# A change to a kernel

A Trainium2 kernel in raw Bass. Each change is traced through the code before it is run; then its result is given, and at the end why.

## The inputs

From the reference program:

~~~python
D_MODEL = 1024
BATCH = 1
SEQ = 1024
DEPTH = 2
DEC_BATCH = 8
DEC_SEQ = 4
PAST_LEN = 4096
PAGE_SIZE = 128
N_HEADS = 8
NOPE_DIM = 64
ROPE_DIM = 32
V_DIM = 64
Q_LORA = 256
KV_LORA = 128
MLA_WIDTH = N_HEADS * V_DIM
GM_GROUPS = 8
GM_HEAD_DIM = 64
GM_WIDTH = GM_GROUPS * GM_HEAD_DIM
CHUNK = 128
IN_WIDTH = Q_LORA + KV_LORA + ROPE_DIM + 2 * GM_WIDTH
D_FF = 4 * D_MODEL
ROPE_THETA = 10000.0
EPS = 1e-6
Q_BLOCK = 128
ATTN_SCALE = (NOPE_DIM + ROPE_DIM) ** -0.5
NEG_INF = -1e30
kernel_name = "hybrid_mla_chunk_gmlp_decode_step"
_drawn_inputs = setup_inputs
def setup_inputs(seed: int = 0) -> dict:
    key = jax.random.key(seed)
    ks = jax.random.split(key, 24)
    n_pages = PAST_LEN // PAGE_SIZE
    n_phys = (DEC_BATCH * n_pages * 5) // 4
    f32 = jnp.float32
    def nrm(k, shape, scale=1.0):
        return jax.random.normal(k, shape, f32) * scale
    def gain(k, shape):
        return 1.0 + 0.1 * jax.random.normal(k, shape, f32)
    page_table = jax.random.permutation(ks[4], n_phys)[:DEC_BATCH * n_pages]
    page_table = page_table.reshape(DEC_BATCH, n_pages).astype(jnp.int32)
    return {
        "x_prompt": nrm(ks[0], (BATCH, SEQ, D_MODEL)),
        "x_sample": nrm(ks[1], (DEC_BATCH, DEC_SEQ, D_MODEL)),
        "cache_kv_latent": nrm(ks[2], (DEPTH, n_phys, PAGE_SIZE, KV_LORA)),
        "cache_k_rope": nrm(ks[3], (DEPTH, n_phys, PAGE_SIZE, ROPE_DIM)),
        "page_table": page_table,
        "norm_mix_pre": gain(ks[5], (DEPTH, D_MODEL)),
        "norm_mix_post": gain(ks[6], (DEPTH, D_MODEL)),
        "w_in": nrm(ks[7], (DEPTH, D_MODEL, IN_WIDTH), D_MODEL ** -0.5),
        "q_norm": gain(ks[8], (DEPTH, Q_LORA)),
        "w_uq": nrm(ks[9], (DEPTH, Q_LORA, N_HEADS, NOPE_DIM + ROPE_DIM), Q_LORA ** -0.5),
        "kv_norm": gain(ks[10], (DEPTH, KV_LORA)),
        "w_uk": nrm(ks[11], (DEPTH, KV_LORA, N_HEADS, NOPE_DIM), KV_LORA ** -0.5),
        "w_uv": nrm(ks[12], (DEPTH, KV_LORA, N_HEADS, V_DIM), KV_LORA ** -0.5),
        "v_norm": gain(ks[13], (DEPTH, GM_WIDTH)),
        "w_spatial": nrm(ks[14], (DEPTH, GM_GROUPS, CHUNK, CHUNK), CHUNK ** -0.5),
        "b_spatial": gain(ks[15], (DEPTH, GM_GROUPS, CHUNK)),
        "w_out": nrm(ks[16], (DEPTH, MLA_WIDTH + GM_WIDTH, D_MODEL), (MLA_WIDTH + GM_WIDTH) ** -0.5),
        "norm_ffn_pre": gain(ks[17], (DEPTH, D_MODEL)),
        "norm_ffn_post": gain(ks[18], (DEPTH, D_MODEL)),
        "w_ff_up": nrm(ks[19], (DEPTH, D_MODEL, D_FF), D_MODEL ** -0.5),
        "w_ff_down": nrm(ks[20], (DEPTH, D_FF, D_MODEL), D_FF ** -0.5),
    }
def setup_inputs(seed=0):
    import zlib
    import numpy as np
    out = dict(_drawn_inputs(seed))
    spreads = {}
    factors = {'cache_k_rope': 4.425, 'q_norm': 5.904}
    for name, (base, spread) in spreads.items():
        noise = np.random.default_rng([zlib.crc32(name.encode()), seed]).standard_normal(out[name].shape)
        drawn = base * np.exp(spread * noise) if base else spread * noise
        out[name] = __import__('jax').numpy.asarray(drawn.astype(out[name].dtype))
    for name, factor in factors.items():
        out[name] = (out[name] * factor).astype(out[name].dtype)
    return out
~~~

## The kernel

This version passes the check below. Parts that the changes do not touch are left out, as marked.

~~~python
from contextlib import ExitStack
import numpy as np
import concourse.bass as bass
from concourse import mybir
F32 = mybir.dt.float32
F32R = mybir.dt.float32r
I32 = mybir.dt.int32
ALU = mybir.AluOpType
ACT = mybir.ActivationFunctionType
AX = mybir.AxisListType
P = 128
D = 1024
# ... lines 13 to 45 left out
QUADS, QB = DB // 4, 4
CHUNKS = PAST // 512
STEPS = QUADS * CHUNKS
# ... lines 49 to 52 left out
JOBS = [(u, j) for u in range(PAIRS) for j in ([0, 7, 1, 6, 2, 5, 3, 4] if u < PAIRS - 1 else [4, 3, 5, 2, 6, 1, 7, 0])]
HALVES = 2 * len(JOBS)
K_AT = {18: (2, 0), 22: (2, 1), 34: (3, 0), 38: (3, 1)}
def ring_table():
    order = []
    for i in range(HALVES):
        ph, c = i % 4, i // 4
        big = JOBS[i // 2][1] >= 4
        order.append((("p", i, 0), "act"))
        if ph == 0 and c > 0:
            order.append((("x", c - 1), "act"))
        if ph == 2 and c % CHUNKS == 0:
# ... lines 65 to 67 left out
        if ph == 0:
            order += [(("d", c, 0), "act"), (("d", c, 1), "act")]
        if ph == 1:
            order += [(("d", c, 2), "dve"), (("d", c, 3), "act")]
        if ph == 2:
            if i in K_AT:
                order.append((("k",) + K_AT[i], "act" if K_AT[i][1] == 0 else "dve"))
        if ph == 3:
            if c == STEPS - 1:
# ... lines 77 to 88 left out
    def __init__(self, sem, per_layer, credit=0):
        self.sem, self.per, self.credit = sem, per_layer, credit
# ... lines 91 to 93 left out
    def value(self, s, more=0):
        v = self.layer * s.per + (s.credit + self.k.get(s, 0) + more)
        for i, steps in self.base:
            if s in steps:
                v = v + i * steps[s]
        return v
# ... lines 100 to 105 left out
        self.at = dict(self.k)
# ... lines 107 to 115 left out
def build(nc, xT, wst, gains, pre, wuq, wuk, wuv, wsp, bsp, cache_c, cache_k, pages, consts,
          yT, o_cp, o_kp, o_cs, o_ks, o_vs, x_spill):
    with ExitStack() as ctx:
# ... lines 119 to 157 left out
        stat = sb("stat", [P, 64])
        marks = sb("marks", [P, QUADS * CHUNKS + 1])
        krows = sb("krows", [P, STEPS], I32)
# ... lines 161 to 187 left out
        ptd = cnf[:, 512:1024].rearrange("p (r n) -> p r n", r=4)
        oacc = [zf[:, 9856:9984], cnf[:, 1024:1152]]
        olat = [cnf[:, 1152:1280], zf[:, 0:128]]
        cks = [f.rearrange("p (b r c) -> p b r c", b=QB, r=4)
# ... lines 192 to 198 left out
        psum = ctx.enter_context(nc.psum_tensor("psum", [P, 8, 512], F32))
        ps = [psum[:, i, :] for i in range(8)]
        S = {}
# ... lines 202 to 279 left out
        o_new = count("o_new", len(JOBS))
        cache_in = [count(f"cache_in{i}", 16 * 4 * QB * len(range(i, STEPS, CBUFS))) for i in range(CBUFS)]
        rope_in = [count(f"rope_in{i}", 16 * len(range(i, STEPS, CBUFS))) for i in range(CBUFS)]
        rk_new = count("rk_new", STEPS)
        ds_full = count("ds_full", STEPS + QUADS)
        dmax = count("dmax", STEPS + QUADS)
        dexp = count("dexp", STEPS + QUADS)
        do_full = count("do_full", STEPS + QUADS)
        do_free = count("do_free", STEPS + QUADS)
        on_new = count("on_new", QUADS)
# ... lines 290 to 316 left out
        def ring_bank(key):
            return ps[4 + RING_AT[key] % 2]
# ... lines 319 to 323 left out
        def val_bank(kb):
            return ps[(4, 5, 1, 3)[kb % 4]][:, :]
        def key_bank(u, h):
            return ps[(0, 2, 4, 5)[2 * u + h]]
# ... lines 328 to 333 left out
        def _(sp):
# ... lines 335 to 341 left out
            for l in range(DEPTH):
                at = Pos(l)
                def gather(c):
                    s = c % CBUFS
                    for b in range(QB):
# ... lines 347 to 349 left out
                        for r, page in enumerate(names):
                            own = slice(32 * r, 32 * r + 32)
                            sp.dma_start(cks[s][own, b].rearrange("p r c -> p (r c)"),
# ... lines 353 to 434 left out
                for c in range(1, STEPS):
# ... lines 436 to 438 left out
                last_raw = [c for c in range(STEPS) if c % CBUFS == 1][-1]
# ... lines 440 to 489 left out
        def _(pool):
# ... lines 491 to 495 left out
            for l in range(DEPTH):
                at = Pos(l)
                def split_tile(s, loads=1):
# ... lines 499 to 502 left out
                    pool.tensor_tensor(wh[:, s, :], raw[:, s, :], ones[:, 0:1].to_broadcast([P, TW]), ALU.mult)
                    pool.drain()
# ... lines 505 to 513 left out
                def gate(t):
# ... lines 515 to 518 left out
                    pool.tensor_tensor(uu, uu, gt[:, t % 2, :, 0:w], ALU.mult).then_inc(gated.sem, 1)
# ... lines 520 to 540 left out
                for c in range(STEPS):
# ... lines 542 to 548 left out
                pool.tensor_tensor(zw[:, 0, 0:TW], raw[:, 0, :], ones[:, 0:1].to_broadcast([P, TW]), ALU.mult)
                pool.drain()
# ... lines 551 to 559 left out
        def _(act):
# ... lines 561 to 570 left out
            def mean_bank(n):
                return ps[6 + n % 2][:, 0:GW]
# ... lines 573 to 578 left out
            def roots(n, r):
                for g in range(NG):
                    logs(g, n, r)
                act.drain()
                act.activation(r[:, :], r[:, :], ACT.Exp, scale=-0.5).then_inc(root_full.sem, 1)
                at.step(root_full)
            def root_of(g):
                logs(g, D, rinv)
                act.drain()
# ... lines 588 to 628 left out
            act.drain()
# ... lines 630 to 634 left out
            for l in range(DEPTH):
# ... lines 636 to 650 left out
                def take_v(t):
# ... lines 652 to 655 left out
                    act.activation(vn[0:m, t % 2, :], ps[6][0:m, :], ACT.Copy).then_inc(vt_free.sem, 1)
# ... lines 657 to 665 left out
                def take_cn(n):
                    act.wait_ge(ct_full.sem, at.value(ct_full, n + 1))
                    src = ps[6 if n == 1 else 7][:, 0:480].rearrange("p (t n) -> p t n", t=3)
# ... lines 669 to 674 left out
                act.activation(wkc, ps[7][:, :], ACT.Copy).then_inc(wkc_new.sem, 1)
# ... lines 676 to 700 left out
                def take_o(k):
                    u, j = JOBS[k]
                    act.wait_ge(o_full.sem, at.value(o_full, k + 1))
                    act.activation(hh[:, u, tok(j)], ps[6][:, 0:P], ACT.Copy).then_inc(o_hi.sem, 1)
# ... lines 705 to 713 left out
                def new_exp(quad):
                    act.wait_ge(dmax.sem, at.value(dmax, quad * (CHUNKS + 1) + 1))
                    act.activation(pd[:, 0:NS], ps[7][:, 0:NS], ACT.Exp, bias=stat[:, 10:11],
                                   accum_out=stat[:, 14:15]).then_inc(dexp.sem, 1)
                def new_pt(quad):
                    turned(("n", quad))
                    act.activation(ptd[0:NS, 0, :], ring_bank(("n", quad))[0:NS, 0:P], ACT.Copy).then_inc(t_act.sem, 1)
                def step_exp(c):
# ... lines 722 to 725 left out
                    act.activation(pd, ps[7][:, :], ACT.Exp, bias=stat[:, 10 + s:11 + s],
                                   accum_out=stat[:, 14 + s:15 + s]).then_inc(dexp.sem, 1)
                def step_pt(c):
                    turned(("x", c))
                    act.activation(ptd, ring_bank(("x", c)).rearrange("p (r n) -> p r n", r=4),
# ... lines 731 to 738 left out
                act.activation(qd.rearrange("p (x h t) -> p h x t", x=DB, h=HEADS),
                               ps[6][:, 0:256].rearrange("p (h x t) -> p h x t", h=HEADS, x=DB),
# ... lines 741 to 755 left out
                for i in range(HALVES):
                    k, ph, c = i // 2, i % 4, i // 4
# ... lines 758 to 762 left out
                    if ph == 2 and c % CHUNKS == 0:
# ... lines 764 to 766 left out
                    if ph == 0:
# ... lines 768 to 771 left out
                    if ph == 1:
# ... lines 773 to 777 left out
                    if ph == 3:
                        step_exp(c)
                        if c == STEPS - 1:
# ... lines 781 to 786 left out
                act.activation(olat[1], ps[7][:, 0:P], ACT.Copy).then_inc(ol_new.sem, 1)
                act.wait_ge(uv_full.sem, at.value(uv_full, 1))
                act.activation(hh[:, 0:4, SEQ:TOK], ps[6][:, 0:P].rearrange("p (u n) -> p u n", u=4),
# ... lines 790 to 825 left out
                def hidden():
                    for j in range(4):
# ... lines 828 to 831 left out
                        act.drain()
# ... lines 833 to 869 left out
        def _(dve):
            dve.memset(stat[:, 26:27], 0.0).then_inc(acc_free.sem, 2)
            dve.memset(stat[:, 27:28], 0.0).then_inc(sq_free.sem, 2)
            def scale_next(gain):
                for u in range(2):
                    by = gain.rearrange("p (k o) -> p k o", o=1).to_broadcast([P, KD, P])
                    w = nxt[u].rearrange("p (k n) -> p k n", k=KD)
                    dve.tensor_tensor(w, w, by, ALU.mult).then_inc(nxt_new.sem, 1)
            dve.wait_ge(pre_in.sem, Pos(0).value(pre_in))
            for half in range(2):
                dve.wait_ge(nxt_in.sem if half else s_half, 32)
                for u in range(2):
                    by = gpre[:, 4 * half:4 * half + 4].rearrange("p (k o) -> p k o", o=1).to_broadcast([P, KD // 2, P])
                    w = nxt[u][:, TW // 2 * half:TW // 2 * half + TW // 2].rearrange("p (k n) -> p k n", k=KD // 2)
                    dve.tensor_tensor(w, w, by, ALU.mult).then_inc(nxt_new.sem, 1)
            for k in range(KD):
# ... lines 886 to 890 left out
                else:
                    dve.drain()
                    ins = dve.tensor_tensor(sacc[:, :], sacc[:, :], tmp[k % 2][:, :], ALU.add)
                ins.then_inc(sq_free.sem, 1)
                if k == KD - 1:
                    dve.drain()
                    dve.memset(stat[:, 24:25], 0.0).then_inc(sum_full.sem, 1)
            for k in range(KD):
                dve.wait_ge(hh_new.sem, k + 1)
                dve.scalar_tensor_tensor(out=hl[:, k, :], in0=x[:, k, :], scalar=gpre[:, k:k + 1],
                                         in1=hh[:, k, :].bitcast(F32), op0=ALU.mult,
                                         op1=ALU.subtract).then_inc(hl_new.sem, 1)
            dve.wait_ge(s_first, 144)
            for l in range(DEPTH):
                at = Pos(l)
                def accumulate(k):
                    sl = (at.layer * SQ_TILES + at.k.get(sq_full, 0)) % 2
                    at.step(sq_full)
                    if k:
                        dve.drain()
# ... lines 911 to 914 left out
                    else:
                        ins = dve.tensor_tensor(sacc[:, :], sacc[:, :], tmp[sl][:, :], ALU.add)
# ... lines 917 to 923 left out
                def finish_sums():
                    dve.drain()
# ... lines 926 to 930 left out
                def after_f(g, pairs):
                    for _ in range(pairs):
# ... lines 933 to 935 left out
                        for u in range(2):
                            dve.drain()
                            ins = dve.tensor_tensor(sacc[:, cols(g)], sacc[:, cols(g)], two[:, u, :], ALU.add)
                        ins.then_inc(fsq_free.sem, 1)
                    finish_sums()
                def low_h(ks, gain):
                    for k in ks:
                        at.step(hh_new)
                        dve.wait_ge(hh_new.sem, at.value(hh_new))
                        dve.scalar_tensor_tensor(out=hl[:, k, :], in0=x[:, k, :], scalar=gain[:, k:k + 1],
                                                 in1=hh[:, k, :].bitcast(F32), op0=ALU.mult,
                                                 op1=ALU.subtract).then_inc(hl_new.sem, 1)
                        at.step(hl_new)
                def new_x(g, p, xin, gain):
# ... lines 950 to 952 left out
                    dve.tensor_tensor(two, two, by_group(rinv, g, 2), ALU.mult)
                    dve.drain()
                    for k in (2 * p, 2 * p + 1):
                        dve.scalar_tensor_tensor(out=x[:, k, cols(g)], in0=z[:, k, cols(g)],
                                                 scalar=gn[:, gain + k:gain + k + 1], in1=xin[:, k, cols(g)],
                                                 op0=ALU.mult, op1=ALU.add).then_inc(x_new.sem, 1)
# ... lines 959 to 967 left out
                dve.tensor_scalar(stat[:, 28:30], gn[:, G_Q:G_Q + 2], SCALE, None, ALU.mult)
                dve.wait_ge(root_full.sem, at.value(root_full))
                def take_z(*units):
                    for u in units:
# ... lines 972 to 974 left out
                        dve.tensor_tensor(groups(z[:, u, :]), acc(u), groups(rinv[:, :]),
                                          ALU.mult).then_inc(acc_free.sem, 1)
                def norm_z(first, n, gain, done):
                    root()
                    for k in range(n):
                        ins = dve.scalar_tensor_tensor(out=z[:, first + k, :], in0=z[:, first + k, :],
                                                       scalar=gain[:, k:k + 1], in1=rin2,
                                                       op0=ALU.mult, op1=ALU.mult)
# ... lines 983 to 1000 left out
                dve.tensor_tensor(kr, z[32:64, Z_K, :], sin[32:64, :], ALU.mult)
                dve.tensor_tensor(z[0:32, Z_K, :], z[0:32, Z_K, :], cos[0:32, :], ALU.mult)
                dve.drain()
                dve.tensor_tensor(z[0:32, Z_K, :], z[0:32, Z_K, :], kr, ALU.add).then_inc(zn_done.sem, 1)
# ... lines 1005 to 1007 left out
                for g in range(GROUPS):
                    dve.tensor_tensor(ws[:, g, :], ws[:, g, :], tril, ALU.mult)
                for g in range(GROUPS):
                    ins = dve.tensor_tensor(wd[:, g, :], wd[:, g, :], cst[0:NS, C_WD - TOK:C_WD - TOK + NS], ALU.mult)
# ... lines 1012 to 1018 left out
                dve.drain()
                def take_q(t):
# ... lines 1021 to 1023 left out
                    else:
                        a = (t - 4) // 2
                        dve.tensor_tensor(groups(turned_q[a][t % 2]), acc(t), groups((cos, sin)[t % 2][:, :]),
                                          ALU.mult).then_inc(q_dve.sem, 1)
                def add_q(a):
                    dve.drain()
                    dve.tensor_tensor(turned_q[a][0], turned_q[a][0], turned_q[a][1], ALU.add).then_inc(qr_new.sem, 1)
                def bias(t):
# ... lines 1032 to 1035 left out
                    src = ps[7][:, 0:4 * w].rearrange("p (a i) -> p a i", a=4)
                    dst = gt[:, t % 2, :, 0:w]
                    if t < NB:
                        ins = dve.tensor_tensor(dst, src, bb, ALU.add)
                    else:
                        for b in range(DB):
                            own = slice(DT * b, DT * b + DT)
                            ins = dve.tensor_tensor(dst[:, :, own], src[:, :, own], bb[:, :, 0:DT], ALU.add)
# ... lines 1044 to 1051 left out
                if l == 0:
                    dve.wait_ge(s_rows, 16 * 16)
                    row = cst[:, C_ROW - TOK:C_ROW - TOK + 1]
                    for i in range(1, 4):
                        dve.tensor_scalar(row8[:, i:i + 1], row, 8.0 * i, -8.0, ALU.is_ge, ALU.mult)
                    dve.drain()
                    dve.tensor_tensor(row8[:, 0:1], row, row8[:, 1:2], ALU.add)
                    dve.drain()
                    dve.tensor_tensor(row8[:, 1:2], row8[:, 2:3], row8[:, 3:4], ALU.add)
                    dve.drain()
                    dve.tensor_tensor(row8[:, 0:1], row8[:, 0:1], row8[:, 1:2], ALU.add)
                    dve.drain()
                    dve.tensor_scalar(krows[:, :], krows[:, :], 8.0, row8[:, 0:1], ALU.mult, ALU.add).then_inc(rows_new.sem, 1)
                else:
                    dve.tensor_scalar(krows[:, :], krows[:, :], float(N_PHYS * 8), None, ALU.add).then_inc(rows_new.sem, 1)
# ... lines 1067 to 1086 left out
                        src = qs[e][NOPE:KQ, :, SEQ:TOK].rearrange("p u (q b t) -> p u q b t", q=QUADS, b=QB)
                        for b in range(QB):
                            dst = qrd[32 * b:32 * b + 32, :, 32 * b:32 * b + 32].rearrange(
                                "p q (u e t) -> p u q e t", u=4, e=2)
                            ins = dve.tensor_copy(dst[:, :, :, e, :], src[:, :, :, b, :])
                    ins.then_inc(qrd_new.sem, 1)
                def turned(key):
                    n = RING_AT[key]
                    assert RING[n][1] == "dve"
                    dve.wait_ge(t_full.sem, at.value(t_full, n + 1))
                def maxima(i):
                    j, e = JOBS[i // 2][1], i % 2
                    dve.wait_ge(s_full.sem, at.value(s_full, i + 1))
                    dve.tensor_reduce(stat[:, 32 + e:33 + e], s_of(e, j), AX.X, ALU.max,
                                      negate=True).then_inc(nmax.sem, 1)
                def normalise(i):
                    j, e = JOBS[i // 2][1], i % 2
                    dve.wait_ge(exped.sem, at.value(exped, i + 1))
                    dve.reciprocal(stat[:, 44 + e:45 + e], stat[:, 36 + e:37 + e])
                    dve.drain()
                    w = (j + 1) * P
                    dve.tensor_scalar(probs[e][:, 0:w], probs[e][:, 0:w], stat[:, 44 + e:45 + e], None,
                                      ALU.mult).then_inc(p_new.sem, 1)
                def take_o(k):
                    u, j = JOBS[k]
                    dve.wait_ge(o_hi.sem, at.value(o_hi, k + 1))
                    dve.tensor_tensor(hl[:, u, tok(j)], ps[6][:, 0:P], hh[:, u, tok(j)].bitcast(F32),
                                      ALU.subtract).then_inc(o_new.sem, 1)
                def take_pt(i):
                    n = JOBS[i // 2][1] - 3
                    turned(("p", i, 1))
                    dve.tensor_copy(pts[2 * (i % 2) + 1][:, 0:n, :],
                                    ring_bank(("p", i, 1))[:, 0:n * P].rearrange(
                                        "p (k n) -> p k n", k=n)).then_inc(t_dve.sem, 1)
                def take_keys(c, b):
                    turned(("d", c, b))
                    dve.tensor_copy(ctt[b], ring_bank(("d", c, b))).then_inc(t_dve.sem, 1)
                def take_ropes(c):
                    s = c % CBUFS
                    at.step(rope_in[s], 16)
                    dve.wait_ge(rope_in[s].sem, at.value(rope_in[s]))
                    dve.transpose(rtt.rearrange("p (t k h) -> p h t k", t=4, k=32), rks[s]).then_inc(rk_new.sem, 1)
                def more_keys(u):
                    turned(("k", u, 1))
                    bank = ring_bank(("k", u, 1))
                    dve.tensor_copy(keys[0:NOPE, 2 * (u % 2), 512:1024], bank[0:NOPE, :])
                    dve.tensor_copy(keys[0:NOPE, 2 * (u % 2) + 1, 512:1024], bank[NOPE:P, :]).then_inc(t_dve.sem, 1)
                def new_max(quad):
                    dve.wait_ge(ds_full.sem, at.value(ds_full, quad * (CHUNKS + 1) + 1))
                    dve.tensor_tensor(ps[7][:, 0:NS], ps[7][:, 0:NS],
                                      cst[:, C_NEW - TOK + NS * quad:C_NEW - TOK + NS * quad + NS], ALU.add)
                    dve.drain()
                    dve.tensor_reduce(stat[:, 10:11], ps[7][:, 0:NS], AX.X, ALU.max,
                                      negate=True).then_inc(dmax.sem, 1)
                def new_out(quad):
                    first = quad * (CHUNKS + 1) + 1
                    dve.wait_ge(dexp.sem, at.value(dexp, first))
                    dve.tensor_copy(stat[:, 23:24], stat[:, 14:15])
                    dve.wait_ge(do_full.sem, at.value(do_full, first))
                    dve.tensor_copy(oacc[quad], ps[6][:, 0:P]).then_inc(do_free.sem, 1)
                    dve.drain()
                def step_max(c):
                    s = (c % CHUNKS + 1) % 2
                    dve.wait_ge(ds_full.sem, at.value(ds_full, c + c // CHUNKS + 2))
                    dve.tensor_reduce(stat[:, 22:23], ps[7][:, :], AX.X, ALU.max, negate=True)
                    dve.drain()
                    dve.tensor_tensor(stat[:, 10 + s:11 + s], stat[:, 22:23], stat[:, 10 + 1 - s:11 + 1 - s],
                                      ALU.min).then_inc(dmax.sem, 1)
                def step_sum(c):
                    s = (c % CHUNKS + 1) % 2
                    dve.wait_ge(dexp.sem, at.value(dexp, c + c // CHUNKS + 2))
                    dve.scalar_tensor_tensor(out=stat[:, 23:24], in0=stat[:, 23:24], scalar=stat[:, 12 + s:13 + s],
                                             in1=stat[:, 14 + s:15 + s], op0=ALU.mult, op1=ALU.add)
                    dve.tensor_copy(stat[:, 6 + s:7 + s], stat[:, 12 + s:13 + s])
                    dve.drain()
                def step_out(c):
                    s = (c % CHUNKS + 1) % 2
# ... lines 1164 to 1175 stand in the diff
                take_key(0, 1)
                take_vals(1)
                take_vals(3)
                low_w(0, at.whole(w_hi, 1))
                paged_ropes()
                take_vals(5)
                low_w(1, at.whole(w_hi, 2))
                maxima(0)
                maxima(1)
                take_key(1, 0)
                take_key(1, 1)
                normalise(0)
                take_vals(7)
                for i in range(HALVES):
                    k, ph, c = i // 2, i % 4, i // 4
                    big = JOBS[k][1] >= 4
                    if i % 2 == 0 and k > 0:
                        take_o(k - 1)
                    if big:
# ... lines 1195 to 1200 stand in the diff
                        take_keys(c, 2)
                        if c == 0:
                            dve.wait_ge(outs.sem, at.value(outs, 64))
                            take_ropes(c)
                    if i + 2 < HALVES:
                        maxima(i + 2)
# ... lines 1207 to 1213 stand in the diff
                        step_max(c)
                        if c % CHUNKS == 0:
                            new_out(c // CHUNKS)
                    if i in K_AT and K_AT[i][1] == 1:
                        more_keys(K_AT[i][0])
                take_o(len(JOBS) - 1)
                step_sum(STEPS - 1)
                step_out(STEPS - 1)
                dve.wait_ge(uv_hi.sem, at.value(uv_hi, 1))
                dve.tensor_tensor(hl[:, 0:4, SEQ:TOK], ps[6][:, 0:P].rearrange("p (u n) -> p u n", u=4),
                                  hh[:, 0:4, SEQ:TOK].bitcast(F32), ALU.subtract).then_inc(uv_new.sem, 1)
                for m in range(UNITS_OUT - 2):
                    accumulate(m)
                    if m == 2:
                        at.step(nxt_in, 32)
                        dve.wait_ge(nxt_in.sem, at.value(nxt_in))
                        scale_next(gn[:, G_FFN_PRE:G_FFN_PRE + KD])
                at.step(acc_full, UNITS_OUT)
                post = (x, G_MIX_POST)
                after_f(0, 1)
                at.step(x_loaded, 16)
                dve.wait_ge(x_loaded.sem, at.value(x_loaded))
                new_x(0, 0, *post)
                new_x(0, 1, *post)
                after_f(1, 1)
                new_x(0, 2, *post)
                new_x(0, 3, *post)
                new_x(1, 0, *post)
                after_f(2, 1)
                for p in range(1, 4):
                    new_x(1, p, *post)
                for p in range(4):
                    new_x(2, p, *post)
                sums(KD)
                low_w(0, at.whole(w_hi, 3))
                low_h(range(EARLY), gn[:, G_FFN_PRE:G_FFN_PRE + KD])
                root()
                def block_of(first, last):
                    def low(j):
                        at.step(hid_h)
                        dve.wait_ge(hid_h.sem, at.value(hid_h))
                        dve.tensor_tensor(hidl[:, j, :], z[:, 10 + j % 2, :], hidh[:, j, :].bitcast(F32),
                                          ALU.subtract).then_inc(hid_l.sem, 1)
                        at.step(hid_l)
                    for j in range(4):
                        at.step(acc_full)
                        dve.wait_ge(acc_full.sem, at.value(acc_full))
                        dve.scalar_tensor_tensor(out=groups(z[:, 8 + j % 2, :]), in0=acc(j), scalar=0.0,
                                                 in1=groups(rinv[:, :]), op0=ALU.max,
                                                 op1=ALU.mult).then_inc(acc_free.sem, 1)
                        dve.drain()
                        dve.memset(stat[:, 25:26], 0.0).then_inc(act_new.sem, 1)
                        at.step(act_new)
                        if first and j == 1:
                            low_h(range(EARLY, KD), gn[:, G_FFN_PRE:G_FFN_PRE + KD])
                            low_w(1, at.whole(w_hi, 4))
                            dve.drain()
                        if j > 0:
                            low(j - 1)
                    low(3)
                    for m in range(UNITS_DOWN if not last else 4):
                        at.step(acc_full)
                        dve.wait_ge(acc_full.sem, at.value(acc_full))
                        if first:
                            ins = dve.tensor_copy(groups(z[:, m, :]), acc(m))
                        else:
                            ins = dve.tensor_tensor(groups(z[:, m, :]), acc(m), groups(z[:, m, :]), ALU.add)
                        ins.then_inc(acc_free.sem, 1)
                        if last and m:
                            accumulate(m - 1)
                    dve.drain()
                block_of(True, False)
                with dve.Fori(0, FB - 2) as i:
                    at.enter(i, {acc_full: 12, act_new: 4, hid_h: 4, hid_l: 4})
                    block_of(False, False)
                    at.leave(FB - 2)
                block_of(False, True)
                accumulate(3)
                def take_down(a, g):
# ... lines 1293 to 1298 left out
                    ins = dve.tensor_tensor(part, two_banks(2 * g + a), part, ALU.add)
# ... lines 1300 to 1336 left out
        def _(pe):
            pe.wait_ge(s_init, 2)
            pe.wait_ge(nxt_new.sem, 2)
            for k, units in [(k, (0, 1)) for k in range(KD - 2)] + [(k, (u,)) for u in range(2) for k in (KD - 2, KD - 1)]:
# ... lines 1341 to 1343 left out
                if k == 5:
                    pe.wait_ge(sum_full.sem, 1)
                    for g in range(NG):
                        if g == 2:
                            pe.wait_ge(mean_read.sem, 1)
                        pe.matmul(ps[6 + g % 2][:, 0:GW], ones[:, :], sacc[:, cols(g)],
# ... lines 1350 to 1357 left out
            for l in range(DEPTH):
# ... lines 1359 to 1395 left out
                def mean(g):
                    pe.wait_ge(mean_read.sem, at.value(mean_full, -1))
                    pe.matmul(ps[6 + at.value(mean_full) % 2][:, 0:GW], ones[:, :], sacc[:, cols(g)],
# ... lines 1399 to 1464 left out
                def turn_v(t):
# ... lines 1466 to 1468 left out
                    for i in range(4):
                        ins = pe.transpose(ps[6][0:m, i * P:(i + 1) * P], z[:, Z_V + i, tok(t)], ident)
                    ins.then_inc(vt_full.sem, 1)
                def mix(t):
# ... lines 1473 to 1479 left out
                    for g in range(GROUPS):
                        e, a = g % 2, g // 2
                        ins = pe.matmul(ps[7][64 * e:64 * e + 64, a * m:a * m + m], vn[0:m, t % 2, g * 64:g * 64 + 64],
# ... lines 1483 to 1488 left out
                def turn_c(n):
                    for t in range(3 * n, 3 * n + 3):
                        m = P if t < NB else NS
                        bank, o = ps[6 if n == 1 else 7], 160 * (t - 3 * n)
# ... lines 1493 to 1503 left out
                for h in range(HEADS):
                    ins = pe.transpose(ps[7][:, h * NOPE:h * NOPE + NOPE], wkt[:, h, :], ident[0:NOPE, 0:NOPE])
# ... lines 1506 to 1508 left out
                pe.wait_ge(ws_ready.sem, at.value(ws_ready))
                for t in range(NB + 1):
                    if t < NB:
                        turn_v(t + 1)
                    if 0 < t < UNITS_Q:
                        q_unit(t)
                    mix(t)
                pe.wait_ge(vt_free.sem, at.value(vt_free, NB + 1))
                for h in range(HEADS):
                    ins = pe.matmul(ps[6][:, NS * h:NS * h + NS], wkt[:, h, :], qs[h % 2][0:NOPE, h // 2, SEQ:TOK],
                                    start=True, stop=True)
                ins.then_inc(qa_full.sem, 1)
                pe.wait_ge(wv_in.sem, at.value(wv_in, 16))
                pe.wait_ge(q_dve.sem, at.value(q_dve, UNITS_Q))
                def evicted(n):
                    _, eng, done = RING[n]
                    if eng == "act":
                        pe.wait_ge(t_act.sem, at.value(t_act, done))
                    else:
                        pe.wait_ge(t_dve.sem, at.value(t_dve, done))
                def ring(key):
                    n = RING_AT[key]
                    if n >= 2:
                        evicted(n - 2)
                    return ring_bank(key)
                def scores(i, h):
                    u, j = JOBS[i // 2]
                    e = i % 2
                    if h == 0 and i >= 2:
                        pe.wait_ge(exped.sem, at.value(exped, i - 1))
                    if i in (32, 33, 48, 49):
                        evicted(RING_AT["k", u, h])
                    w = min(512, (j + 1) * P - 512 * h)
                    last = h == j // 4
                    ins = pe.matmul(ps[2 * e + h][:, 0:w], qs[e][0:KQ, u, tok(j)],
                                    keys[0:KQ, 2 * (u % 2) + e, 512 * h:512 * h + w], start=True, stop=not last)
                    if last:
                        pe.matmul(ps[2 * e + h][:, w - P:w], idr[:, :], trir[:, :], start=False,
                                  stop=True).then_inc(s_full.sem, 1)
                def turn_p(i, n):
                    j, e = JOBS[i // 2][1], i % 2
                    if n == 0:
                        pe.wait_ge(p_new.sem, at.value(p_new, i + 1))
                    bank = ring(("p", i, n))
                    for kb in range(4 * n, min(j + 1, 4 * n + 4)):
                        ins = pe.transpose(bank[:, (kb % 4) * P:(kb % 4 + 1) * P], probs[e][:, kb * P:(kb + 1) * P], ident)
                    ins.then_inc(t_full.sem, 1)
                def values(k):
                    u, j = JOBS[k]
                    for e in range(2):
                        evicted(RING_AT["p", 2 * k + e, 0])
                        if j >= 4:
                            evicted(RING_AT["p", 2 * k + e, 1])
                    pe.wait_ge(o_new.sem, at.value(o_new))
                    pe.wait_ge(do_free.sem, at.value(do_free))
                    for kb in range(j + 1):
                        for e in range(2):
                            ins = pe.matmul(ps[6][64 * e:64 * e + 64, 0:P],
                                            vals[:, kb, (2 * u + e) * VD:(2 * u + e) * VD + VD],
                                            pts[2 * e + kb // 4][:, kb % 4, :], start=(kb == 0), stop=(kb == j),
                                            skip_group_check=True, tile_position=(0, 64 * e))
                    ins.then_inc(o_full.sem, 1)
                    at.step(o_new)
                def rows_of(b):
                    return slice(32 * b, 32 * b + 32)
                def q_of(quad, b):
                    return qd[:, (quad * QB + b) * 32:(quad * QB + b) * 32 + 32]
                def turn_keys(c, b):
                    s = c % CBUFS
                    if b == 0:
                        at.step(cache_in[s], 64 * QB)
                        pe.wait_ge(cache_in[s].sem, at.value(cache_in[s]))
                    bank = ring(("d", c, b))
                    for r in range(4):
                        ins = pe.transpose(bank[:, r * P:(r + 1) * P], cks[s][:, b, r, :], ident)
                    ins.then_inc(t_full.sem, 1)
# ... lines 1585 to 1590 stand in the diff
                    for b in range(QB):
                        pe.matmul(ps[7][rows_of(b), :], q_of(quad, b), ctt[b], start=True, stop=False,
                                  skip_group_check=True, tile_position=(0, 32 * b))
                    pe.matmul(ps[7][:, :], qrd[:, quad, :], rtt, start=False, stop=True,
                              skip_group_check=True).then_inc(ds_full.sem, 1)
                def step_turn(c):
                    pe.wait_ge(dexp.sem, at.value(dexp, c + c // CHUNKS + 2))
                    bank = ring(("x", c))
                    for r in range(4):
                        ins = pe.transpose(bank[:, r * P:(r + 1) * P], pd[:, r * P:(r + 1) * P], ident)
                    ins.then_inc(t_full.sem, 1)
# ... lines 1602 to 1612 stand in the diff
                    at.step(do_free)
                def new_scores(quad):
                    if quad == 0:
                        pe.wait_ge(ct_free.sem, at.value(ct_free, 3))
                        pe.wait_ge(qrd_new.sem, at.value(qrd_new, 1))
                    if quad:
                        pe.wait_ge(dexp.sem, at.value(dexp, CHUNKS + 1))
                    for b in range(QB):
                        pe.matmul(ps[7][rows_of(b), 0:NS], q_of(quad, b), z[:, Z_C, SEQ:TOK], start=True, stop=False,
                                  skip_group_check=True, tile_position=(0, 32 * b))
                    pe.matmul(ps[7][:, 0:NS], qrd[:, quad, :], kn, start=False, stop=True,
                              skip_group_check=True).then_inc(ds_full.sem, 1)
                def new_turn(quad):
                    pe.wait_ge(dexp.sem, at.value(dexp, quad * (CHUNKS + 1) + 1))
                    bank = ring(("n", quad))
                    pe.transpose(bank[0:NS, 0:P], pd[:, 0:NS], ident).then_inc(t_full.sem, 1)
                def new_values(quad):
                    evicted(RING_AT["n", quad])
                    pe.wait_ge(o_new.sem, at.value(o_new))
                    pe.matmul(ps[6][:, 0:P], ptd[0:NS, 0, :], cn[0:NS, NB, 0:CL], start=True,
                              stop=True).then_inc(do_full.sem, 1)
                    at.step(do_free)
                def out_part(u, ks, gs=range(NG), first=4, last=3):
                    for k in ks:
                        ins = passes(wh[:, u, k * P:k * P + P], wl[:, u, k * P:k * P + P], hh, hl, u, k, gs,
                                     k == first, k == last)
                    return ins
                keys_of(0, 0, key_bank(0, 0)[:, :]).then_inc(k_full.sem, 1)
                keys_of(0, 1, key_bank(0, 1)[:, :]).then_inc(k_full.sem, 1)
                for kb in range(4):
                    vals_of(kb)
                pe.wait_ge(mix_free.sem, at.value(mix_free, NB + 1))
                turn_c(0)
                pe.wait_ge(qa_new.sem, at.value(qa_new, 1))
                turn_c(1)
                pe.wait_ge(v_act.sem, at.value(v_act, 1))
                vals_of(4)
                pe.wait_ge(v_dve.sem, at.value(v_dve, 1))
                vals_of(5)
                pe.wait_ge(k_act.sem, at.value(k_act, 2))
                pe.wait_ge(k_dve.sem, at.value(k_dve, 2))
                pe.wait_ge(kr_in.sem, at.value(kr_in, 16))
                pe.wait_ge(qr_in.sem, at.value(qr_in, 16 * HEADS))
                pe.wait_ge(s_rnd, 1)
                assert JOBS[0][1] < 4
                scores(0, 0)
                scores(1, 0)
                pe.wait_ge(v_act.sem, at.value(v_act, 3))
                keys_of(1, 0, key_bank(1, 0)[:, :]).then_inc(k_full.sem, 1)
                pe.wait_ge(v_dve.sem, at.value(v_dve, 3))
                keys_of(1, 1, key_bank(1, 1)[:, :]).then_inc(k_full.sem, 1)
                vals_of(6)
                vals_of(7)
                pe.wait_ge(ct_free.sem, at.value(ct_free, 1))
                turn_c(2)
                pe.wait_ge(k_act.sem, at.value(k_act, 4))
                pe.wait_ge(k_dve.sem, at.value(k_dve, 4))
                pe.wait_ge(v_act.sem, at.value(v_act, 4))
                pe.wait_ge(v_dve.sem, at.value(v_dve, 4))
                for i in range(HALVES):
                    k, ph, c = i // 2, i % 4, i // 4
                    big = JOBS[k][1] >= 4
# ... lines 1675 to 1680 stand in the diff
                        step_turn(c - 1)
                    if ph == 2 and c % CHUNKS == 0:
                        new_turn(c // CHUNKS)
                    if i + 2 < HALVES:
                        scores(i + 2, 0)
                    if big:
                        turn_p(i, 1)
                    if ph == 0:
                        turn_keys(c, 0)
                    if ph == 1:
                        turn_keys(c, 2)
                    if next_big:
# ... lines 1693 to 1700 stand in the diff
                        turn_keys(c, 3)
                    if ph == 2:
                        step_scores(c)
                        if c % CHUNKS == 0:
                            new_values(c // CHUNKS)
                    if i in K_AT:
                        u, h = K_AT[i]
                        keys_of(u, h, ring(("k", u, h))).then_inc(t_full.sem, 1)
                    if ph == 3:
                        if c == STEPS - 1:
                            take_tile()
                            at.step(acc_free)
                            pe.wait_ge(acc_free.sem, at.value(acc_free, -2))
                            pe.wait_ge(exped.sem, at.value(exped, HALVES))
                            pe.wait_ge(gate_l.sem, at.value(gate_l, NB + 1))
                            out_part(0, (4, 5, 6, 7))
                            step_turn(c)
                        if c == CHUNKS:
                            pe.wait_ge(on_new.sem, at.value(on_new, 1))
                            pe.transpose(ring(("f", 0))[:, 0:P], oacc[0], ident).then_inc(t_full.sem, 1)
                values(len(JOBS) - 1)
                take_tile()
                at.step(acc_free)
                pe.wait_ge(acc_free.sem, at.value(acc_free, -2))
                evicted(len(RING) - 2)
                evicted(len(RING) - 1)
                out_part(1, (4, 5))
                step_values(STEPS - 1)
                out_part(1, (6, 7))
                pe.wait_ge(on_new.sem, at.value(on_new, 2))
                pe.transpose(ps[7][:, 0:P], oacc[1], ident).then_inc(of_full.sem, 1)
                pe.wait_ge(o_new.sem, at.value(o_new))
                out_part(0, (0,), (0, 1))
                evicted(RING_AT["f", 0])
                pe.wait_ge(ol_new.sem, at.value(ol_new, 1))
                pe.wait_ge(do_free.sem, at.value(do_free))
                for quad in range(QUADS):
                    lat = olat[quad].rearrange("p (b h t) -> p h b t", b=QB, h=HEADS)
                    for h in range(HEADS):
                        o = NS * (h // 2) + 16 * quad
                        ins = pe.matmul(ps[6][64 * (h % 2):64 * (h % 2) + 64, o:o + 16], wv[:, h * VD:h * VD + VD],
                                        lat[:, h], start=True, stop=True, skip_group_check=True,
                                        tile_position=(0, 64 * (h % 2)))
                ins.then_inc(uv_full.sem, 1)
                out_part(1, (0,), (0, 1))
                pe.wait_ge(uv_new.sem, at.value(uv_new, 1))
                out_part(0, (0,), (2,))
                out_part(0, (1, 2, 3)).then_inc(acc_full.sem, 1)
                held[0] = 1
                out_part(1, (0,), (2,))
                out_part(1, (1, 2, 3)).then_inc(acc_full.sem, 1)
                at.step(acc_full, 2)
                held[0] = 1
                take_tile()
                at.step(acc_free)
                pe.wait_ge(acc_free.sem, at.value(acc_free, -2))
                for k in range(KD):
                    ins = passes(zw[:, 0, k * P:k * P + P], zw[:, 1, k * P:k * P + P], hh, hl, 0, k, range(NG),
                                 k == 0, k == KD - 1)
                ins.then_inc(acc_full.sem, 1)
                at.step(acc_full)
                held[0] = 1
                for m in range(3, UNITS_OUT - 2):
                    take_tile()
                    dense(m % 2, lambda k: k * P, KD, hh, hl, m % 2, True)
                for g in range(NG):
                    for u in range(2):
                        if g == 0:
                            take_tile()
                            at.step(acc_free)
                            pe.wait_ge(acc_free.sem, at.value(acc_free, -2))
                        if g >= 1 and u == 1:
                            mean_of(g - 1)
                        for k in range(KD):
                            ins = three(two_banks(g)[:, u, :], slot_w(u, k * P), k, hh, hl, g, k == 0, k == KD - 1)
                    if g < NG - 1:
# ... lines 1777 to 1926 left out
    ins = [nc.dram_tensor(k, v.shape, mybir.dt.from_np(v.dtype), kind="ExternalInput").ap() for k, v in arrays.items()]
# ... lines 1928 to 1938 left out
~~~

## The check

Each version is built for the chip and then run in the instruction-level simulator with its race detector on. The run must end, and the outputs must be finite and agree with the reference within bounds. A version can fail by a data race, a semaphore race, a deadlock, NaN or inf, wrong values, a read of memory that it has not written, or a refusal by the build. The simulator fills memory that was never written with NaN and refuses most reads of bytes that still belong to an earlier tile.

## Change 1, to the kernel above

~~~diff
--- before.py
+++ after.py
@@ -1164,12 +1164,13 @@
                     quad = c // CHUNKS
                     dve.wait_ge(do_full.sem, at.value(do_full, out_of_step(c)))
                     dve.scalar_tensor_tensor(out=oacc[quad], in0=oacc[quad], scalar=stat[:, 6 + s:7 + s],
-                                             in1=ps[6][:, 0:P], op0=ALU.mult, op1=ALU.add).then_inc(do_free.sem, 1)
+                                             in1=ps[7][:, 0:P], op0=ALU.mult, op1=ALU.add).then_inc(do_free.sem, 1)
                     dve.drain()
                     if c % CHUNKS == CHUNKS - 1:
                         dve.reciprocal(stat[:, 22:23], stat[:, 23:24])
                         dve.drain()
                         dve.tensor_scalar(oacc[quad], oacc[quad], stat[:, 22:23], None, ALU.mult).then_inc(on_new.sem, 1)
+                        dve.drain()
                 gate_low(NB)
                 dve.wait_ge(vs_out.sem, at.value(vs_out, 16))
                 take_key(0, 0)
@@ -1195,6 +1196,8 @@
                         take_pt(i)
                     if i + 1 < HALVES:
                         normalise(i + 1)
+                    if ph == 2 and c > 0:
+                        step_out(c - 1)
                     if ph == 0 and c > 0:
                         take_ropes(c)
                     if ph == 1:
@@ -1207,7 +1210,6 @@
                     if ph == 0:
                         if c > 0:
                             step_sum(c - 1)
-                            step_out(c - 1)
                         if c % CHUNKS == 0:
                             new_max(c // CHUNKS)
                     if ph == 2:
@@ -1585,6 +1587,7 @@
                 def step_scores(c):
                     quad = c // CHUNKS
                     pe.wait_ge(dexp.sem, at.value(dexp, c + quad + 1))
+                    pe.wait_ge(do_free.sem, at.value(do_free))
                     for b in range(QB):
                         evicted(RING_AT["d", c, b])
                     pe.wait_ge(rk_new.sem, at.value(rk_new, c + 1))
@@ -1602,11 +1605,12 @@
                 def step_values(c):
                     s = c % CBUFS
                     evicted(RING_AT["x", c])
-                    pe.wait_ge(o_new.sem, at.value(o_new))
+                    if c % CHUNKS == CHUNKS - 1 and c < STEPS - 1:
+                        pe.wait_ge(dexp.sem, at.value(dexp, (c // CHUNKS + 1) * (CHUNKS + 1) + 1))
                     pe.wait_ge(do_free.sem, at.value(do_free))
                     for r in range(4):
                         for b in range(QB):
-                            ins = pe.matmul(ps[6][rows_of(b), 0:P], ptd[:, r, rows_of(b)], cks[s][:, b, r, :],
+                            ins = pe.matmul(ps[7][rows_of(b), 0:P], ptd[:, r, rows_of(b)], cks[s][:, b, r, :],
                                             start=(r == 0), stop=(r == 3), skip_group_check=True,
                                             tile_position=(0, 32 * b))
                     ins.then_inc(do_full.sem, 1)
@@ -1675,6 +1679,8 @@
                     next_big = i + 2 < HALVES and JOBS[k + 1][1] >= 4
                     if ph == 2:
                         values(k - 1)
+                        if c > 0:
+                            step_values(c - 1)
                     turn_p(i, 0)
                     if ph == 0 and c > 0:
                         values(k - 1)
@@ -1693,8 +1699,6 @@
                         scores(i + 2, 1)
                     if ph == 0:
                         turn_keys(c, 1)
-                        if c > 0:
-                            step_values(c - 1)
                         if c % CHUNKS == 0:
                             new_scores(c // CHUNKS)
                     if ph == 1:
~~~

### Trace

1. Hunks, in order.
 - `step_out` reads `ps[7][:, 0:P]` instead of `ps[6]`, and a `dve.drain()` follows the final scaling of `oacc[quad]`.
 - DVE calls `step_out(c - 1)` at ph 2, after `normalise(i + 1)`. The call after `step_sum(c - 1)` at ph 0 is removed.
 - `step_scores` gains a wait on `do_free`.
 - `step_values` writes `ps[7]`, loses its `o_new` wait and gains a `dexp` wait for c = 7.
 - PE calls `step_values(c - 1)` at ph 2 after `values(k - 1)`. The ph 0 call is removed.

2. Sizes: CHUNKS = 4096/512 = 8, QUADS = 2, STEPS = 16, HALVES = 64. Each layer has 18 events on each of `ds_full`, `dexp`, `do_full` and `do_free`.

3. First trip, bank 7. At i=0 `new_scores(0)` writes columns 0:NS. At i=2 `step_scores(0)` waits dexp ≥ 1 and do_free at its current position, where no event of this layer is pending, then fills the bank. `new_values(0)` still writes bank 6, and `new_out(0)` reads it there. At i=4 `step_turn(0)` waits dexp ≥ 2, so ACT has read the scores. At i=6 `step_values(0)` overwrites columns 0:128. `step_max(0)` read the bank before dmax, and dmax precedes that exp. No reader remains.

4. Could `step_scores(1)` overwrite the product before DVE reads it? `step_values(0)` ends with `at.step(do_free)`, so the new wait in `step_scores` asks for 2: `new_out(0)` and `step_out(0)`. The second increment sits on the instruction that reads `ps[7]`. That wait orders the reuse.

5. Quad change, c = 8. At i=32 `step_turn(7)` sees dexp ≥ 9 and `new_scores(1)` writes `ps[7][:, 0:NS]`. DVE masks and reduces those columns and ACT exponentiates them as event 10. At i=34 `step_values(7)` would destroy them, but it first waits (0+1)*9+1 = 10. Then `step_scores(8)` waits dexp 8+1+1 = 10 and the `do_free` of `step_out(7)`. The earlier `new_scores(1)` follows `step_scores(7)`, which already waited for `step_out(6)`.

6. Does the event order still match the thresholds? At i=34 PE runs `step_values(7)` (do_full 9), then `new_values(1)` (10). DVE runs `step_out(7)` before `new_out(1)`, whose threshold is 1*9+1 = 10. The sequence new, steps 0–7, new, steps 8–15 is what it was.

7. `ptd` now lives longer. `step_pt(7)` fills it and `step_values(7)` reads it at i=34. `new_pt(1)` waits for the transpose of `new_turn(1)`, issued later on PE. The Trainium skill's TensorE page says matmuls complete in program order, so that `t_full` covers the read. In ordinary trips `step_turn(c)` comes after `step_values(c-1)` likewise.

8. DVE scratch. `step_sum(c-1)` copies the factor to `stat[:, 6+s]` and drains. `step_out(c-1)` reads it two halves later, and the next `step_sum` uses the other slot. At c=8 `step_out(7)` takes `stat[:, 23:24]` before `new_out(1)` replaces it. `stat[:, 22:23]` is reused by `step_max(8)` only after the added drain. `new_exp(1)` overwrites `stat[:, 14:15]`, which `step_sum(7)` reads (s=0), but its dmax comes from `new_max(1)`, after the drained `step_sum(7)`.

9. Bank 6 without the `o_new` wait: `step_values` no longer touches it. `values(k)` still waits `o_new` and `do_free`. `new_values(1)` waits for `take_o(16)`, first on DVE at i=34, and `values(17)` at i=36 waits for `new_out(1)`.

10. Is there a cycle? PE at i=34 emits `values(16)`, `step_values(7)`, `turn_p`, scores, then `step_scores(8)`. DVE before `step_out(7)` needs `take_pt(34)` if big and `normalise(35)`. The PE work behind both is issued before `step_scores(8)`. `maxima(36)` follows `step_out`, and `scores(36, ·)` needs only exped 35. The dexp 10 wait now precedes `turn_p(34, 0)`. `new_max(1)` is at i=32 on DVE, but the place of `new_exp(1)` on ACT is in left-out lines. The old `new_turn(1)` needed the same event in this half.

11. `cks` slots are held until a later `do_full`. The gather waits are left out. `step_values(c-1)` still issues before `turn_keys(c+1, 0)`, so even two slots need not close a cycle if they wait on `do_full`.

12. Last trip: `step_turn(15)` sees the last exp, then `step_values(15)` writes bank 7 and `step_out(15)` reads it. The transpose into `ps[7]` waits on_new ≥ 2, after that read. The `ps[6]` up-projection waits `o_new` and `do_free`.

13. Operands: `step_out` has one PSUM input, as the PSUM page requires. Four quadrant groups with `start=(r == 0)` clear only their own quadrants, and no scores group is open.

14. The riskiest access is `step_values(7)` over the new-token scores, closed by the dexp ≥ 10 wait. Reuse of the product is closed by the `do_free` wait in `step_scores`. The forecast is a pass, with remaining doubt in the unseen ACT and gather order.

Verdict before the run: it passes the check (chance of passing: 88 in 100).

### Result

The version passed the check. It also gave the right result on a Trainium2 chip.

## Why change 1 passed

A near version failed with a data race:

~~~text
RaceCondition: Single-core race (core 0)
WRITE(stat) without proper synchronization with prior op READ(stat) which is DVE instruction #357, but this WRITE is only synchronized with DVE instructions through #356.
Prior Instruction I-7690 : DVE TensorScalarPtr out=[dt.float32@z_set+9856:[[12672, 128], [1, 128]]] in=[dt.float32@z_set+9856:[[12672, 128], [1, 128]], dt.float32@stat_set+22:[[64, 128], [1, 1]]] op0=AluOpType.mult reverse0=False op1=AluOpType.bypass reverse1=False apply_transpose=False is_tensor_scalar_addr=False is_scalar_tensor_tensor=False is_tensor_tensor_scan=False negate_second_output=False  update:S[on_new]++1
[cut]
~~~

From that version to this one:

~~~diff
--- before.py
+++ after.py
@@ -1171,4 +1171,5 @@
                         dve.drain()
                         dve.tensor_scalar(oacc[quad], oacc[quad], stat[:, 22:23], None, ALU.mult).then_inc(on_new.sem, 1)
+                        dve.drain()
                 gate_low(NB)
                 dve.wait_ge(vs_out.sem, at.value(vs_out, 16))
~~~

The easiest place to break was `stat[:, 22:23]` at the change of quad. In the passing kernel, `step_out(7)` ran at i=32. Its last instruction reads that column as a scalar, and `new_max(1)` followed with its own `dve.drain()` before `step_max(8)` rewrote the column.

The change moves `step_out(7)` to i=34. Only `maxima(36)`, which has no drain, now stands between that read and the `dve.tensor_reduce(stat[:, 22:23], ...)` of `step_max(8)`. The semaphores do not cover the read: `do_free` is incremented by the earlier `scalar_tensor_tensor`, and the scaling increments `on_new`, for which DVE does not wait there. The added `dve.drain()` after the scaling orders the read before the write.

The near version differs by that line alone. Its message names the prior read: I-7690, DVE #357, a multiply on `z_set+9856` (`oacc[0]`) with `stat_set+22`, update `on_new`. The writer is synchronized only through #356, likely the reciprocal, which the drain after it covers. The writer itself is cut from the message, and is likely the reduce of `step_max(8)`.

The deciding rule comes from the message: DVE program order alone does not order a write after an earlier read. The skill's Vector page states the need only for read-after-write. The near version on a chip: not run.

The trace in hindsight. The forecast was right. Step 8 decided it: `stat[:, 22:23]` is reused by `step_max(8)` "only after the added drain", the line whose removal gives the near version's race. It named neither the vanished protection, the drain in `new_max(1)` among others, nor the reading instruction. Step 14 ranked another access as riskiest. Recounted: 18 events per semaphore, `dexp` 9 for `step_turn(7)` and 10 for the new-token exp, `do_full` 9 for `step_values(7)`. 

Steps 10 and 11 rested on left-out ACT and gather lines; the simulator run ended, so they form no deadlock there. The chip run, reported separately, also gave the right result.

To carry over. When a block is moved along one engine's queue, list the scratch columns its last instructions read and find the drain or wait before the next write to each, since the old neighbour may have supplied it.
